# A change to a kernel

A Trainium2 kernel in raw Bass. Each change is traced through the code before it is run; then its result is given, and at the end why.

## The inputs

From the reference program:

~~~python
D_MODEL = 1024
BATCH = 1
SEQ = 256
DEPTH = 1
N_META = 16
D_MIX = D_MODEL
D_HYENA = D_MIX // 2
D_HGRN = D_MIX - D_HYENA
HYENA_ORDER = 2
SHORT_CONV = 3
FILTER_EMB = 33
FILTER_BANDS = (FILTER_EMB - 1) // 2
FILTER_HIDDEN = 64
DECAY_TARGET = 1e-2
FAST_DECAY_PCT = 0.3
SLOW_DECAY_PCT = 1.5
HGRN_HEAD_DIM = 128
HGRN_HEADS = D_HGRN // HGRN_HEAD_DIM
CHUNK = 64
N_GROUPS = 8
EXPERTS_PER_GROUP = 8
N_EXPERTS = N_GROUPS * EXPERTS_PER_GROUP
TOP_K = 2
D_EXPERT = D_MODEL // 2
MOE_BLOCK = 128
D_HYENA_PROJ = (HYENA_ORDER + 1) * D_HYENA
D_HGRN_PROJ = 5 * D_HGRN
D_IN_PROJ = D_HYENA_PROJ + D_HGRN_PROJ
EPS = 1e-6
DEPTH_2 = 2
N_MEM = 256
N_BRANCH = 5
BRANCH_WIDTH = D_MODEL // 2
N_HEADS = 4
HEAD_DIM = BRANCH_WIDTH // N_HEADS
SB_BLOCK = 128
GMLP_BLOCK = 128
GM_GROUPS = 4
CONV_WIDTH = 4
ROPE_BASE = 10000.0
_first_inputs = second_inputs
_narrow_inputs = second_inputs
_drawn_inputs = setup_inputs
def setup_inputs(seed=0):
    out = dict(first_inputs(seed))
    for name, value in second_inputs(seed + 1).items():
        if name != "x":
            out[name + "_2"] = value
    return out
def setup_inputs(seed=0):
    import zlib
    import numpy as np
    out = dict(_drawn_inputs(seed))
    spreads = {}
    factors = {'lb_bwd': 4.615,
     'b_fgate_2': 26.088,
     'hgrn_norm': 3.975,
     'filt_freq': 3.375,
     'hyena_norm': 2.772,
     'norm_ffn': 3.011}
    for name, (base, spread) in spreads.items():
        noise = np.random.default_rng([zlib.crc32(name.encode()), seed]).standard_normal(out[name].shape)
        drawn = base * np.exp(spread * noise) if base else spread * noise
        out[name] = jnp.asarray(drawn.astype(out[name].dtype))
    for name, factor in factors.items():
        out[name] = (out[name] * factor).astype(out[name].dtype)
    return out
~~~

## The kernel

This version passes the check below. Parts that the changes do not touch are left out, as marked.

~~~python
import math
from contextlib import ExitStack
import numpy as np
import concourse.bass as bass
from concourse import mybir
F32 = mybir.dt.float32
I32 = mybir.dt.int32
ALU = mybir.AluOpType
ACT = mybir.ActivationFunctionType
AX = mybir.AxisListType.X
P = 128
D = 1024
KD = D // P
SEQ = 256
META = 16
T = META + SEQ
HALF = D // 2
# ... lines 18 to 27 left out
NE, NG, EPG = 64, 8, 8
CAP = 32
GRP = 4
NGRP = NE // GRP
FE = HALF
LAYERS = 2
NH, HD = 4, 128
# ... lines 35 to 45 left out
WSLOT = 4096
LN_EXP = "natural_log_exp_and_others"
RING = 6
# ... lines 49 to 55 left out
HEAD_SUMS = ((3, 0), (3, 1), (2, 1), (6, 0))
RING2 = 3
SLOT2 = (2, 0, 1)
UNIT_GROUPS = [("gm_v",), ("sb_v",), ("sb_q",), ("sb_k",), ("mem_k",), ("sb_z", "xa_q"), ("mem_v",), ("xa_z",), ("ml_q", "ml_k"),
               ("ml_v",), ("ml_o",), ("ml_z",), ("rt_q", "rt_k"), ("rt_v",), ("gm_u",), ("rt_z", "gm_z")]
MEM_GROUPS = (("mem_k",), ("mem_v",))
ON_TOKENS = ("mem_v", "sb_v", "ml_v", "rt_v", "gm_v")
MERGE_ORDER = (4, 0, 1, 3, 2)
SHARED_W = 28300
class Pack:
    def __init__(self):
        self.parts, self.at, self.n = [], {}, 0
    def add(self, name, a):
        a = np.asarray(a, np.float32)
        full = np.zeros((P, a.shape[1]), np.float32)
        full[: a.shape[0]] = a
        self.at[name] = (self.n, a.shape[1])
        self.parts.append(full)
        self.n += a.shape[1]
    def array(self):
        return np.ascontiguousarray(np.concatenate(self.parts, axis=1))
def tiles_of(a):
    out = np.zeros((3 * P, a.shape[1]), np.float32)
    out[: a.shape[0]] = a
    return out.reshape(3, P, -1).transpose(1, 0, 2).reshape(P, -1)
def shape_constants():
    c = Pack()
    i = np.arange(P)
    c.add("ident", np.eye(P))
    c.add("ones", np.ones((P, P)))
    c.add("before", i[:, None] < i[None, :])
    c.add("notbefore", i[:, None] >= i[None, :])
    c.add("keymask", np.concatenate([i[:, None] < np.arange(SEQ)[None, :], i[:, None] < i[None, :]], axis=1))
    s = np.arange(P)
    t = np.arange(CHH)
    c.add("causal", s[:, None] <= t[None, :])
    c.add("anticausal", s[:, None] >= t[None, :])
    half = HD // 2
    inv = (np.float32(10000.0) ** (-(np.arange(half, dtype=np.float32) / np.float32(half)))).astype(np.float32)
    c.add("inv_freq", np.concatenate([-inv, inv])[:, None])
# ... lines 96 to 101 stand in the diff
    return c
def layer_constants():
    c = Pack()
    i = np.arange(P)
    earlier = np.zeros((P, SEQ))
    earlier[:, :P] = np.where(i[:, None] <= i[None, :], 0.0, -BIG)
    c.add("causal_neg", earlier)
    lg = np.log(1.0 - 2.0 ** (-5.0 - np.arange(NH)))
    weight = np.zeros((P, NH, 3 * P))
    for at, kt, qs in ((0, 0, np.arange(SEQ)), (SEQ, 1, np.arange(P, SEQ))):
        ks = kt * P + i
        age = qs[None, :] - ks[:, None]
        w = np.where((qs // CH)[None, :] >= (ks // CH)[:, None], np.exp(lg[:, None, None] * np.abs(age)[None]) * SCALE, 0.0)
        weight[:, :, at:at + len(qs)] = w.transpose(1, 0, 2)
    c.add("rt_weight", weight.reshape(P, -1))
    return c
def filter_constants():
    c = Pack()
    th = np.pi * (2 * np.arange(NF) + 1) / (2 * T)
    ang = np.arange(T)[:, None] * th[None, :]
    none = np.zeros((T, NFP - NF))
    c.add("cos", tiles_of(np.concatenate([np.cos(ang), none], axis=1)))
    c.add("sin", tiles_of(np.concatenate([np.sin(ang), none], axis=1)))
    icos, isin = np.cos(ang).T / T, np.sin(ang).T / T
    c.add("icos", np.concatenate([icos[0:P], icos[P:2 * P]], axis=1))
    c.add("isin", np.concatenate([isin[0:P], isin[P:2 * P]], axis=1))
    rest = np.zeros((P, T))
    for i, part in enumerate((icos, isin, -icos, isin)):
        rest[32 * i:32 * i + NF - 2 * P] = part[2 * P:]
    c.add("irest", rest)
    return c
def filter_features():
    c = Pack()
    f = np.float32
    pos = np.arange(T, dtype=f)
    t = (pos / f(T - 1)).astype(f)
    bands = np.linspace(1e-4, 15, 16, dtype=f)
    ang = (f(2.0 * math.pi / T) * pos[:, None] * bands[None, :]).astype(f)
# ... lines 140 to 144 left out
def cols(v):
    v = np.asarray(v)
    return v.reshape(-1, P).T
def first_params(a):
# ... lines 149 to 158 left out
    c.add("filt_b1", np.asarray(a["filt_b1"]).T)
    c.add("filt_b2", np.asarray(a["filt_b2"]).T)
    c.add("filt_freq", np.asarray(a["filt_freq"]).T)
    return c
def layer_params(a, l):
# ... lines 164 to 169 left out
    c.add("b_i", np.asarray(a["b_igate_2"][l])[:, None])
    c.add("b_f", np.concatenate([np.zeros(FG, np.float32), np.asarray(a["b_fgate_2"][l])])[:, None])
    return c
class Chain:
    def __init__(self, eng, sem):
        self.eng, self.sem, self.base, self.n = eng, sem, 0, 0
    def tick(self, ins):
        self.n += 1
        ins.then_inc(self.sem, 1)
    def link(self, ins):
        self.tick(ins)
        self.eng.wait_ge(self.sem, self.base + self.n)
    def turn(self, i, per, start):
        self.base, self.n = start + i * per, 0
# ... lines 184 to 201 left out
        last = pe.matmul(out, ones, squares[:, k, :], start=(k == 0), stop=(k == n - 1))
    last.then_inc(done, 1)
def norm_rstd(act, chain, out, total, width, eps, done):
    chain.link(act.activation(out, total, ACT.Ln, bias=eps, scale=1.0 / width))
    act.activation(out, out, ACT.Exp, scale=-0.5).then_inc(done, 1)
def build_program(nc, d, spot):
    with ExitStack() as ctx:
        named = {}
        def sem(name):
            if name not in named:
                named[name] = nc.alloc_semaphore(name)
            return named[name]
        ring = ctx.enter_context(nc.sbuf_tensor("ring", [P, RING, WSLOT], F32))
# ... lines 215 to 217 left out
        ps = ctx.enter_context(nc.psum_tensor("ps", [P, 8, 512], F32))
# ... lines 219 to 221 left out
        param1 = lay.take(sum(w for _, w in spot["first"].values()))
# ... lines 223 to 230 left out
        def C(name, rows=P):
            at, w = spot["shape"][name]
            return const[0:rows, at:at + w]
        def P1(name, i=None, rows=P):
            at, w = spot["first"][name]
            return param1[0:rows, at:at + w] if i is None else param1[0:rows, at + i:at + i + 1]
        ident, ones, eps = C("ident"), C("ones"), C("eps")
# ... lines 238 to 244 left out
        scratch = ring[:, RING - 2:RING, :].rearrange("p a b -> p (a b)")
# ... lines 246 to 249 left out
        assert m2.at <= 2 * WSLOT
# ... lines 251 to 325 left out
        spare = ring[:, RING2:RING, :].rearrange("p a b -> p (a b)")
# ... lines 327 to 351 left out
        assert lw.at <= (RING - RING2) * WSLOT
# ... lines 353 to 359 left out
        assert lw.at <= (RING - RING2) * WSLOT
# ... lines 361 to 382 left out
        def unit_slot(u):
            return ring[:, SLOT2[u % RING2], :]
        def layer_unit(sp, u):
            width = 3072 if any(plan.merge_unit <= u < plan.out_unit for plan in plans) else WSLOT
            sp.dma_start(unit_slot(u)[:, 0:width], d["w_layers"][u, :, 0:width]).then_inc(w3_in[u % RING2], 16)
        def layers_sync(sp):
# ... lines 389 to 392 left out
            for k in range(0, KD, 2):
                sp.wait_ge(sem("x_out"), (LAYERS - 1) * KD + k + 2)
                sp.dma_start(out[:, k:k + 2, :], x_tok[:, k:k + 2, :]).then_inc(sem("out"), 16)
            sp.wait_ge(sem("out"), 16 * KD // 2)
        def layers_pe(pe):
            for plan in plans:
# ... lines 399 to 474 left out
                for hd in range(NH):
# ... lines 476 to 480 left out
                    pe.matmul(bank[:, 0:3 * P], C("notbefore"), sb_sp, start=True, stop=False, skip_group_check=True)
# ... lines 482 to 621 left out
        def layers_act(act):
# ... lines 623 to 625 left out
            for plan in plans:
# ... lines 627 to 629 left out
                def take(name, i, dst, scale=None):
# ... lines 631 to 635 left out
                    ins = act.copy(dst, src) if scale is None else act.mul(dst, src, scale)
                    ins.then_inc(sem(f"job_out{j % 2}"), 1)
# ... lines 638 to 641 left out
                if l == 0:
                    for k in range(KD):
                        act.activation(an[:, k, :], x_tok[:, k, :], ACT.Square, scale=P1("norm_final", k)).then_inc(sem("sq_pre"), 1)
                        act.activation(post_sq[:, k, :], x_tok[:, k, :], ACT.Square).then_inc(sem("sq_last"), 1)
                else:
                    for k in range(KD):
                        act.wait_ge(sem("x_out"), (l - 1) * KD + k + 1)
                        act.mul(x_gain[:, k, :], x_tok[:, k, :], P2(l, "norm_pre", k)).then_inc(sem("x_gain"), 1)
                        act.activation(an[:, k, :], x_tok[:, k, :], ACT.Square).then_inc(sem("sq_pre"), 1)
# ... lines 651 to 657 left out
                norm_rstd(act, lc, rstd[:, 0:SEQ], ps[:, 3, 0:SEQ], D, eps if l else C("eps_squared"), sem("pre_r"))
                if l == 0:
                    norm_rstd(act, lc, esig[:, 0, :], ps[:, 3, SEQ:2 * SEQ], D, eps, sem("final_r"))
# ... lines 661 to 663 left out
                for m in range(2):
                    j = job("gm_v", m)
                    job_done(act, j)
                    ins = act.activation(gm_v[:, m, :], ps[:, bank_of("gm_v", j), :], ACT.Gelu_apprx_tanh, scale=pre_col[:, m:m + 1])
                    ins.then_inc(sem(f"job_out{j % 2}"), 1)
# ... lines 669 to 765 left out
                for half in range(2):
                    act.dma_start(xr(rt_turned)[64 * half:64 * half + 64, :], rt_qk[64 - 64 * half:128 - 64 * half, :]).then_inc(sem("in_turned"), 16)
# ... lines 768 to 797 left out
                norm_rstd(act, lc, rstd[:, 0:SEQ], ps[:, 2, 0:SEQ], D, eps, sem("post_r"))
        def layers_dve(dve):
            vc = Chain(dve, sem("dve_layer_chain"))
            link, tick = vc.link, vc.tick
            link(dve.tensor_scalar(mean_of, ones, 1.0 / P, None, ALU.mult))
            for plan in plans:
# ... lines 804 to 818 left out
                if l == 0:
                    for k in range(KD):
                        dve.tensor_scalar(x_gain[:, k, :], x_tok[:, k, :], P1("norm_final", k), P2(l, "norm_pre", k), ALU.mult, ALU.mult).then_inc(sem("x_gain"), 1)
# ... lines 822 to 826 left out
                for k in range(1, KD):
                    w("sq_pre", KD, k + 1)
                    ins = dve.tensor_tensor(an[:, 0, :], an[:, 0, :], an[:, k, :], ALU.add)
                    if k < KD - 1 or l == 0:
                        link(ins)
                    else:
                        ins.then_inc(sem("pre_sum"), 1)
# ... lines 834 to 838 left out
                link(dve.tensor_scalar(keyneg, C("keymask"), BIG, -BIG, ALU.mult, ALU.add))
# ... lines 840 to 843 left out
                else:
                    dve.wait_ge(sem("final_r"), 1)
                    for k in range(KD):
                        dve.scalar_tensor_tensor(x_tok[:, k, :], x_tok[:, k, :], P1("norm_final", k), esig[:, 0, :], ALU.mult, ALU.mult).then_inc(sem("x_kept"), 1)
# ... lines 848 to 852 left out
                tick(dve.memset(gm_st[:, :, 6:8], 0.0))
                tick(dve.bn_aggr(gm_mv[:, 0, :], gm_st[:, 0, 0:6]))
                dve.bn_aggr(gm_mv[:, 1, :], gm_st[:, 1, 0:6]).then_inc(sem("gm_var"), 1)
                w("in_layer", 32, 32)
                tick(dve.memset(gm_ws[CH:P, :, 0:CH], 0.0))
# ... lines 858 to 860 left out
                link(dve.tensor_tensor(gm_v, gm_v, gm_rows[:, 0, :].unsqueeze(1).to_broadcast([P, 2, HALF]), ALU.mult))
                dve.tensor_tensor(gm_v, gm_v, gm_rows[:, 1, :].unsqueeze(1).to_broadcast([P, 2, HALF]), ALU.add).then_inc(sem("gm_n"), 1)
                w("gm_ps", 1, 1)
                for g in range(4):
                    dve.tensor_tensor(y_all[:, 2, g, :].rearrange("p (n t) -> p n t", n=2), ps[:, 6 + g // 2, (g % 2) * SEQ:(g % 2 + 1) * SEQ].rearrange("p (n t) -> p n t", n=2),
                                      gm_rows[:, 2, g * P:(g + 1) * P].unsqueeze(1).to_broadcast([P, 2, P]), ALU.add).then_inc(sem("gm_mix"), 1)
                def sb_softplus(hd):
                    w("sb_ln", NH, hd + 1)
                    link(dve.scalar_tensor_tensor(sb_sp, sb_z[:, hd % 2, :], 0.0, sb_sp, ALU.max, ALU.add))
                    dve.tensor_tensor(sb_sp, sb_sp, C("keymask"), ALU.mult).then_inc(sem("sb_sp"), 1)
# ... lines 871 to 886 left out
                def xa_max(hd):
                    w("xl_ps", NH, hd + 1)
                    mx = xa_s[:, 2 * hd, 0:2]
                    link(dve.tensor_reduce(mx, ps[:, 2 + hd % 2, :].rearrange("p (s m) -> p s m", s=2), AX, ALU.max))
                    dve.tensor_scalar(mx, mx, -SCALE, None, ALU.mult).then_inc(sem("xa_max"), 1)
                def xa_share(hd):
# ... lines 893 to 896 left out
                    dve.tensor_tensor(p_, p_, sm.unsqueeze(2).to_broadcast([P, 2, SEQ]), ALU.mult).then_inc(sem("xa_p"), 1)
                def convolve(name, hd):
# ... lines 899 to 902 left out
                    for t in range(1, 4):
                        ins = dve.scalar_tensor_tensor(dst, wide[:, i, t:t + SEQ], P2(l, tap, 4 * t + hd), dst, ALU.mult, ALU.add)
                        if i == 7 and t == 3:
                            ins.then_inc(sem("ml_conv"), 1)
                        else:
                            link(ins)
# ... lines 909 to 927 left out
                tick(dve.tensor_tensor(xr(ml_q), xr(ml_q), wide_flat[:, 0:4 * SEQ], ALU.mult))
                link(dve.scalar_tensor_tensor(xr(ml_k), xr(ml_k), SCALE, wide_flat[:, 4 * SEQ:8 * SEQ], ALU.mult, ALU.mult))
                dve.nop().then_inc(sem("ml_qk"), 1)
                def centre_values(name, v, sums, done):
                    for m in range(2):
                        evacuated(dve, job(name, m))
                        heads = v[:, m, :].rearrange("p (h n) -> p h n", h=NH)
                        link(dve.tensor_reduce(sums[:, m, :], heads, AX, ALU.add))
                        dve.scalar_tensor_tensor(heads, sums[:, m, :].unsqueeze(2).to_broadcast([P, NH, HD]), -1.0 / HD, heads, ALU.mult, ALU.add).then_inc(sem(done), 1)
# ... lines 937 to 943 left out
                link(dve.tensor_tensor_scan(g3, C("zeros", 4), g2, 0.0, ALU.add, ALU.add))
                dve.tensor_tensor(g0, g0, g3, ALU.subtract).then_inc(sem("mg_r"), 1)
                w("mg_r", 2, 1)
                link(dve.tensor_tensor_scan(g4, C("zeros", 4), g0, 0.0, ALU.add, ALU.max))
                tick(dve.tensor_scalar(ml_rows[0:4, 0:SEQ], g4, -1.0, None, ALU.mult))
# ... lines 949 to 983 left out
                for i in range(4):
                    t, qk = (v.rearrange("p (h t) -> p h t", t=SEQ)[:, 2 * i:2 * i + 2, :] for v in (xr(rt_turned), rt_qk))
                    tick(dve.tensor_tensor(t, t, rope[:, 0:1, :].to_broadcast([P, 2, SEQ]), ALU.mult))
                    link(dve.tensor_tensor(qk, qk, rope[:, 1:2, :].to_broadcast([P, 2, SEQ]), ALU.mult))
# ... lines 988 to 1028 left out
                for i in range(1, KD):
                    w("post_sq", KD, i + 1)
                    ins = dve.tensor_tensor(post_sq[:, 0, :], post_sq[:, 0, :], post_sq[:, i, :], ALU.add)
                    if i < KD - 1:
                        link(ins)
                    else:
                        ins.then_inc(sem("post_sum"), 1)
                w("post_r", 1, 1)
                for k in range(0, KD, 2):
                    tick(dve.scalar_tensor_tensor(post[:, k, :], post[:, k, :], P2(l, "norm_post", k), rstd[:, 0:SEQ], ALU.mult, ALU.mult))
                    link(dve.scalar_tensor_tensor(post[:, k + 1, :], post[:, k + 1, :], P2(l, "norm_post", k + 1), rstd[:, 0:SEQ], ALU.mult, ALU.mult))
                    for i in (k, k + 1):
                        dve.tensor_tensor(x_tok[:, i, :], x_tok[:, i, :], post[:, i, :], ALU.add).then_inc(sem("x_out"), 1)
# ... lines 1042 to 1049 left out
        m5 = Layout(ring[:, RING - 3, :])
# ... lines 1051 to 1055 left out
        assert m5.at <= WSLOT
# ... lines 1057 to 1064 left out
        xn = e1.take(2, D)
        logits = e1.take(2, NG + NE)
        pick = e1.take(2, NE)
        slot_of = e1.take(2, NE)
        chosen = e1.take(2, NE)
        small = e1.take(24, 16)
        onehot = e1.take(2, P)
        weighted = e1.take(2, P)
        xg = e1.take(KD, P)
        back = e1.take(SEQ)
        gate_e = e1.take(FE)
        mid = e1.take(FE)
        mid_t = e1.take(FE // P, P)
        y_slot = e1.take(D)
        router = Layout(arena, free_at).take(KD, NG + NE)
        assert KD * (NG + NE) <= 3 * NF
        tok_col = rstd[:, SEQ:SEQ + 2]
        assert e1.at == free_at + EXPERT_W, e1.at - free_at
        mem_w_at = SHARED_W - 2 * WSLOT
        assert kept_end <= mem_w_at
        mem_w = [arena[:, mem_w_at + i * WSLOT:mem_w_at + (i + 1) * WSLOT] for i in range(2)]
# ... lines 1086 to 1088 left out
        x_tok = h[:, :, META:T]
# ... lines 1090 to 1097 left out
        def _(sp):
# ... lines 1099 to 1104 left out
            for u, unit in enumerate(UNIT_ORDER):
                if u >= 3:
                    sp.wait_ge(sem("strip"), 4 * (u - 2))
                sp.dma_start(ring[:, SLOT1[u % 3], :], d["w_first"][unit]).then_inc(sem(f"w1_in{u % 3}"), 16)
# ... lines 1109 to 1116 left out
            def expert_unit(v, g, free):
                s = (v + 2) % RING
                sp.wait_ge(sem("unit_free"), free + v + 1)
                src = d["w_experts"][bass.ds(g * 12 + v, 1), :, :].rearrange("a p n -> (a p) n")
                sp.dma_start(ring[:, s, :], src).then_inc(sem(f"w2_in{s}"), 16)
# ... lines 1122 to 1129 left out
            n_rounds = sp.value_load(rounds[0:1, 0:1], min_val=1, max_val=SEQ // CAP)
            with sp.Fori(1, n_rounds * NGRP) as it:
                g = sp.snap(it % NGRP)
                for v in range(12):
                    expert_unit(v, g, it * 12)
            for u in range(RING2):
                sp.wait_ge(sem("unit_free"), n_rounds * (NGRP * 12) + (SLOT2[u] - 2) % RING + 1)
                layer_unit(sp, u)
        @block.tensor
        def _(pe):
            def weights(n):
                if n % 4 == 0:
                    pe.wait_ge(sem(f"w1_in{n // 4 % 3}"), 16 * (n // 12 + 1))
                return ring[:, SLOT1[n // 4 % 3], :].rearrange("p (s k m) -> p s k m", s=4, k=KD)[:, n % 4]
# ... lines 1144 to 1251 left out
            def head_sum(hd):
                bank, half = HEAD_SUMS[hd]
                pe.wait_ge(sem("sq_head"), hd + 1)
                pe.matmul(ps[:, bank, half * SEQ:(half + 1) * SEQ], ones, head_sq[:, hd, :], start=True, stop=True).then_inc(sem("ss_head"), 1)
# ... lines 1256 to 1327 left out
            pe.sem_inc(sem("unit_free"), 4)
# ... lines 1329 to 1331 left out
            def route(c):
                pe.wait_ge(sem("gained"), c + 1)
                for tt in range(2):
                    last = pe.matmul(ps[:, 2, tt * (NG + NE):(tt + 1) * (NG + NE)], an[:, c, tt * P:(tt + 1) * P], router[:, c, :],
                                     start=(c == 0 and tt == 0), stop=(c == KD - 1), skip_group_check=True)
                if c == KD - 1:
                    last.then_inc(sem("logits_ps"), 1)
                for tt in range(2):
                    last = pe.transpose(ps[:, (3, 6, 4, 5)[c // 4 * 2 + tt], c % 4 * P:(c % 4 + 1) * P], an[:, c, tt * P:(tt + 1) * P], ident)
                    if c % 4 == 3:
                        last.then_inc(sem("xn_ps"), 1)
                pe.wait_ge(sem("sq_ffn"), c + 1)
                for tt in range(2):
                    last = pe.matmul(ps[:, 7, tt:tt + 1], out_sq[:, c, tt * P:(tt + 1) * P], ones[:, 0:1],
                                     start=(c == 0 and tt == 0), stop=(c == KD - 1), skip_group_check=True)
                if c == KD - 1:
                    last.then_inc(sem("ss_ffn"), 1)
            for n in range(4, KD):
                if n >= 6:
                    job_evacuated(pe, WOVEN + n - 2)
                for k in range(KD):
                    last = pe.matmul(ps[:, n % 2, 0:SEQ], w_out[n][:, k, :], mixed(k), start=(k == 0), stop=(k == KD - 1))
                last.then_inc(sem("strip"), 1)
                if n == 5:
                    pe.wait_ge(sem("in_router"), 16)
                    pe.wait_ge(sem("rstd_mem"), 1)
                    for c in range(4):
                        route(c)
                if n == 6:
                    route(4)
                if n == 7:
                    for c in range(5, KD):
                        route(c)
                    pe.sem_inc(sem("unit_free"), 2)
            pe.wait_ge(sem("chosen"), 1)
            pe.wait_ge(sem("tok_col"), 1)
            pe.matmul(ps[:, 7, 0:NE], C("before"), chosen[:, 0, :], start=True, stop=True)
            pe.matmul(ps[:, 7, NE:2 * NE], ones, chosen[:, 0, :], start=True, stop=False)
# ... lines 1370 to 1377 stand in the diff
                                         onehot[:, tt, :], start=(tt == 0), stop=(tt == 1))
                last.then_inc(sem("gather_ps"), 1)
# ... lines 1380 to 1388 stand in the diff
                        for e in range(GRP):
                            last = pe.matmul(ps[CAP * e:CAP * (e + 1), v // 4, :], xg[:, (v % 4) * 2 + k, CAP * e:CAP * (e + 1)],
                                             w[:, k, e, :], start=(v % 4 == 0 and k == 0), stop=(v % 4 == 3 and k == 1))
                    last.then_inc(sem("unit_free"), 1)
                    if v == 3 and mem_job is not None:
                        pe.wait_ge(sem("in_mem_w"), 32)
                        pe.wait_ge(sem("mem_t0"), KD)
                        t = mem_w[mem_job // NH].rearrange("p (s k m) -> p s k m", s=4, k=KD)
                        for k in range(KD):
                            if mem_job < NH:
                                last = pe.matmul(ps[:, 6, 0:SEQ], t[:, mem_job, k, :], mem_t0[:, k, :], start=(k == 0), stop=(k == KD - 1))
                            else:
                                m = mem_job - NH
                                last = pe.matmul(ps[:, 6, :], mem_t0[:, k, m * P:(m + 1) * P], t[:, :, k, :], start=(k == 0), stop=(k == KD - 1))
                        last.then_inc(sem("mem_ps"), 1)
                pe.wait_ge(sem("mid"), it + 1)
                if mem_job is not None:
                    pe.wait_ge(sem("mem_kv"), mem_job + 1)
                for c in range(FE // P):
                    last = pe.transpose(ps[:, 6, c * P:(c + 1) * P], mid[:, c * P:(c + 1) * P], ident)
                last.then_inc(sem("mid_ps"), 1)
                pe.wait_ge(sem("mid_t"), it + 1)
# ... lines 1411 to 1427 stand in the diff
            n_rounds = pe.value_load(rounds[0:1, 0:1], min_val=1, max_val=SEQ // CAP)
            with pe.Fori(PEELED, n_rounds * NGRP) as it:
                expert_group(it)
        @block.scalar
        def _(act):
            ac = Chain(act, sem("act_chain"))
            act.preload_act_table_set(LN_EXP)
            act.wait_ge(sem("in_h"), 16)
            norm_squares(act, xr(h), xr(a), sem("sq_mix"))
            act.wait_ge(sem("in_const"), 16)
            act.wait_ge(sem("ss_mix"), 1)
            norm_rstd(act, ac, rstd, ps[:, 3, 0:T], D, eps, sem("rstd_mix"))
            act.wait_ge(sem("hid_arg"), 1)
            act.activation(hid[0:64, :], hid[0:64, :], ACT.Sin).then_inc(sem("hid_act"), 1)
            def log_forget(it):
                hd, bwd, b = it // 2, it % 2, it % 2
                act.activation(f_rel[:, b, :], hg[:, 4 + 4 * bwd + hd, :], ACT.Ln, bias=lb[:, bwd, 0, hd:hd + 1],
                               scale=lb[:, bwd, 1, hd:hd + 1]).then_inc(sem("log_f"), 1)
            def scan_exp(it):
                b = it % 2
                act.wait_ge(sem("cum"), it + 1)
                act.activation(f_q[:, b, :], f_rel[:, b, :], ACT.Exp).then_inc(sem("scan_exp"), 1)
                act.activation(f_kk[:, b, :], f_rel[:, b, :], ACT.Exp, scale=-1.0).then_inc(sem("scan_exp"), 1)
                act.activation(decay[:, b, :], decay[:, b, :], ACT.Exp).then_inc(sem("scan_exp"), 1)
            for n in range(WOVEN + 1):
                j = strip_of(n)
                if j == 1:
                    act.wait_ge(sem("hid_arg"), 2)
                    act.activation(hid[0:64, :], hid[0:64, :], ACT.Sin).then_inc(sem("hid_act"), 1)
                if n == 20:
                    act.wait_ge(sem("strip_out0"), 7)
                    log_forget(0)
                if n == 21:
                    scan_exp(0)
                if n == LEAD:
                    for i in range(10):
                        o, ft, part = i // 5, i % 5 // 2, i % 5 % 2
# ... lines 1465 to 1491 left out
            def head_rstd(hd):
                act.wait_ge(sem("ss_head"), hd + 1)
                bank, half = HEAD_SUMS[hd]
                norm_rstd(act, ac, head_sq[:, hd, :], ps[:, bank, half * SEQ:(half + 1) * SEQ], P, eps, sem("rstd_head"))
# ... lines 1496 to 1547 left out
            norm_rstd(act, ac, hn_mem, ps[:, 7, 0:SEQ], D, eps, sem("rstd_mem"))
            for c in range(KD):
                job_evacuated(act, WOVEN + c)
                act.activation(out_sq[:, c, :], x_tok[:, c, :], ACT.Square).then_inc(sem("sq_ffn"), 1)
            act.wait_ge(sem("ss_ffn"), 1)
            norm_rstd(act, ac, tok_col, ps[:, 7, 0:2], D, eps, sem("tok_col"))
            act.wait_ge(sem("tok_col"), 1)
            for n, bank in enumerate((3, 6, 4, 5)):
                tt, half = n % 2, n // 2
                act.wait_ge(sem("xn_ps"), n + 1)
                act.activation(xn[:, tt, half * 512:(half + 1) * 512], ps[:, bank, :], ACT.Copy, scale=tok_col[:, tt:tt + 1]).then_inc(sem("xn"), 1)
# ... lines 1559 to 1562 left out
            def expert_group(it, mem_job=None):
                act.wait_ge(sem("back_ps"), it + 1)
                act.copy(back, ps[:, 7, 0:SEQ]).then_inc(sem("back"), 1)
                act.wait_ge(sem("unit_free"), it * 12 + 6 + 4)
                act.activation(gate_e, ps[:, 0, :], ACT.Exp, scale=-1.0).then_inc(sem("gate_exp"), 1)
                if mem_job is not None:
                    act.wait_ge(sem("mem_ps"), mem_job + 1)
                    if mem_job < NH:
                        act.copy(mem_k0[:, mem_job, :], ps[:, 6, 0:SEQ]).then_inc(sem("mem_kv"), 1)
                    else:
                        act.copy(mem_v0[:, mem_job - NH, :], ps[:, 6, :]).then_inc(sem("mem_kv"), 1)
                act.wait_ge(sem("mid_ps"), it + 1)
                act.copy(xr(mid_t), ps[:, 6, :]).then_inc(sem("mid_t"), 1)
# ... lines 1576 to 1578 left out
            n_rounds = act.value_load(rounds[0:1, 0:1], min_val=1, max_val=SEQ // CAP)
            with act.Fori(PEELED, n_rounds * NGRP) as it:
                expert_group(it)
        @block.vector
        def _(dve):
            vc = Chain(dve, sem("dve_chain"))
            link, tick = vc.link, vc.tick
# ... lines 1586 to 1637 left out
            link(dve.tensor_scalar(ang, ang, C("inv_freq"), None, ALU.mult))
            for i, turn in ((0, 0.0), (1, 0.25)):
                r = rope[:, i, :]
                link(dve.tensor_scalar(tmp, ang, 0.5 / math.pi, turn, ALU.mult, ALU.add))
# ... lines 1642 to 1645 left out
                link(dve.tensor_scalar(r, r, 2 * math.pi * turn, None, ALU.add))
# ... lines 1647 to 1653 left out
            tick(dve.tensor_scalar(lb[:, :, 1, :], lb[:, :, 0, :], -1.0, 1.0, ALU.mult, ALU.add))
            link(dve.tensor_scalar(lb[:, :, 2, :], lb[:, :, 0, :], -1.0, None, ALU.add))
            dve.wait_ge(sem("filt_ps"), 12)
            def conv_stage(n):
# ... lines 1658 to 1662 left out
                elif k < 4:
# ... lines 1664 to 1678 left out
                    tick(dve.tensor_tensor(yc, uc, kc, ALU.mult))
                    tick(dve.tensor_tensor(t1, us, ks, ALU.mult))
                    tick(dve.tensor_tensor(ys, uc, ks, ALU.mult))
                    link(dve.tensor_tensor(t2, us, kc, ALU.mult))
                    tick(dve.tensor_tensor(yc, yc, t1, ALU.subtract))
# ... lines 1684 to 1704 left out
            def decays(it):
# ... lines 1706 to 1711 left out
                link(dve.tensor_tensor_scan(cum[:, order], C("run"), rel[:, order], 0.0, ALU.mult, ALU.add))
                c3, r3 = cum.rearrange("p (c t) -> p c t", t=CHH), rel.rearrange("p (c t) -> p c t", t=CHH)
                mid_at, end_at = (CHH - 1 - MIDH, 0) if bwd else (MIDH, CHH - 1)
                link(dve.tensor_tensor(r3, c3, c3[:, :, mid_at:mid_at + 1].to_broadcast([P, NCH, CHH]), ALU.subtract))
                from_chunk, to_chunk = (slice(1, NCH), slice(0, NCH - 1)) if bwd else (slice(0, NCH - 1), slice(1, NCH))
                dve.tensor_tensor(decay[:, b, :], r3[:, from_chunk, end_at], c3[:, to_chunk, mid_at], ALU.add).then_inc(sem("cum"), 1)
            def scan_inputs(it):
                hd, bwd, b = it // 2, it % 2, it % 2
                dve.wait_ge(sem("scan_exp"), 3 * it + 3)
                tick(dve.scalar_tensor_tensor(f_q[:, b, :], hg[:, hd, :], lb[:, bwd, 2, hd:hd + 1], f_q[:, b, :], ALU.mult, ALU.mult))
# ... lines 1722 to 1754 left out
            for it in range(2 * NH):
                b = it % 2
                dve.wait_ge(sem("scores_ps"), it + 1)
                mask = C("anticausal" if it % 2 else "causal", CHH).unsqueeze(1).to_broadcast([CHH, NCH, CHH])
# ... lines 1759 to 1770 left out
                for n, i in enumerate(chunks):
                    if n == 0:
                        link(dve.tensor_scalar(st[:, i, :], u[:, i, :], dec[:, i:i + 1], None, ALU.mult))
                    else:
                        link(dve.tensor_tensor(st[:, i, :], st[:, chunks[n - 1], :], u[:, i, :], ALU.add))
                        ins = dve.tensor_scalar(st[:, i, :], st[:, i, :], dec[:, i:i + 1], None, ALU.mult)
                        if n < NCH - 2:
                            link(ins)
                        else:
                            ins.then_inc(sem("state"), 1)
# ... lines 1781 to 1794 left out
            for c in range(KD):
# ... lines 1796 to 1799 left out
                dve.tensor_scalar(an[:, c, :], x_tok[:, c, :], P1("norm_ffn", c), None, ALU.mult).then_inc(sem("gained"), 1)
# ... lines 1801 to 1809 left out
            def bc(v, n):
                return v.to_broadcast([P, 2, n])
            def first_max(values, best, hot, t1):
                link(dve.tensor_reduce(best, values, AX, ALU.max))
                link(dve.tensor_tensor(t1, values, bc(best, 8), ALU.is_ge))
                link(dve.scalar_tensor_tensor(t1, t1, -64.0, eight, ALU.mult, ALU.add))
                link(dve.tensor_reduce(first, t1, AX, ALU.min))
                link(dve.tensor_tensor(hot, t1, bc(first, 8), ALU.is_equal))
            eight = C("eight").unsqueeze(1).to_broadcast([P, 2, 8])
            g_hot, e_sel, e1_hot, e2_hot, t1 = sm(3), sm(4), sm(5), sm(6), sm(8)
            g_max, e1_max, e2_max, second, first, total, top = (sm(i, 1) for i in (0, 1, 9, 7, 10, 11, 3))
            total, w1, w2 = small[:, 22:24, 0:1], small[:, 22:24, 1:2], small[:, 22:24, 2:3]
            dve.wait_ge(sem("logits_ps"), 1)
            link(dve.tensor_copy(xr(logits), ps[:, 2, 0:2 * (NG + NE)]))
            lg, le = logits[:, :, 0:NG], logits[:, :, NG:NG + NE]
            first_max(lg, g_max, g_hot, t1)
            link(dve.tensor_tensor(sm(2), lg, bc(g_max, 8), ALU.subtract))
            link(dve.tensor_tensor(pick.rearrange("p t (g e) -> p t g e", g=NG), le.rearrange("p t (g e) -> p t g e", g=NG),
                                   g_hot.unsqueeze(3).to_broadcast([P, 2, NG, EPG]), ALU.mult))
            for tt in range(2):
                (link if tt else tick)(dve.tensor_reduce(e_sel[:, tt, :], pick[:, tt, :].rearrange("p (g e) -> p e g", g=NG), AX, ALU.add))
            first_max(e_sel, e1_max, e1_hot, t1)
            link(dve.scalar_tensor_tensor(e_sel, e1_hot, -BIG, e_sel, ALU.mult, ALU.add))
            first_max(e_sel, e2_max, e2_hot, t1)
            dve.tensor_tensor(second, e2_max, e1_max, ALU.subtract).then_inc(sem("route_arg"), 1)
            def spread(out, per_expert):
                for tt in range(2):
                    ins = dve.tensor_tensor(out[:, tt, :].rearrange("p (g e) -> p g e", g=NG), g_hot[:, tt, :].unsqueeze(2).to_broadcast([P, NG, EPG]),
                                            per_expert[:, tt, :].unsqueeze(1).to_broadcast([P, NG, EPG]), ALU.mult)
                    (link if tt else tick)(ins)
            link(dve.tensor_tensor(t1, e1_hot, e2_hot, ALU.add))
            spread(chosen, t1)
            dve.nop().then_inc(sem("chosen"), 1)
            dve.wait_ge(sem("route_exp"), 4)
            link(dve.tensor_reduce(total, sm(2), AX, ALU.add))
            link(dve.tensor_scalar(w1, second, 1.0, None, ALU.add))
            link(dve.tensor_tensor(w1, w1, total, ALU.mult))
            link(dve.reciprocal(w1, w1))
            link(dve.tensor_tensor(w2, w1, second, ALU.mult))
            link(dve.tensor_tensor(e1_hot, e1_hot, bc(w1, 8), ALU.mult))
            link(dve.tensor_tensor(e2_hot, e2_hot, bc(w2, 8), ALU.mult))
            link(dve.tensor_tensor(e1_hot, e1_hot, e2_hot, ALU.add))
            spread(pick, e1_hot)
# ... lines 1853 to 1859 stand in the diff
            dve.wait_ge(sem("rounds"), 1)
# ... lines 1861 to 1882 stand in the diff
                    dve.tensor_tensor(gate_e, ps[:, 0, :], gate_e, ALU.mult).then_inc(sem("gated"), 1)
# ... lines 1884 to 1897 stand in the diff
                dve.wait_ge(sem("round_end"), r + 1)
        block_one.close()
        nc.clear_and_free_semaphores(list(named.values()))
        named.clear()
        nc.all_engine_barrier()
        with nc.Block() as block:
            @block.sync
            def _(sp):
                layers_sync(sp)
            @block.tensor
            def _(pe):
                layers_pe(pe)
            @block.scalar
            def _(act):
                layers_act(act)
            @block.vector
            def _(dve):
                layers_dve(dve)
INPUTS = ["const", "fourier", "features", "param1", "filt_w1", "filt_w2", "filt_w3", "h", "w_first", "router",
          "w_experts", "w_mem", "positions", "mem", "w_layers", "param2", "late", "w_if", "gm_ws", "gm_rows"]
def strips(w):
    w = np.asarray(w)
    n = w.shape[1] // P
    return w.reshape(KD, P, n, P).transpose(2, 1, 0, 3).reshape(n, P, KD * P)
def units(s):
    return s.reshape(-1, 4, P, KD * P).transpose(0, 2, 1, 3).reshape(-1, P, WSLOT)
def expert_units(gate, up, down):
# ... lines 1925 to 1931 stand in the diff
    shape, fourier, features, first = shape_constants(), filter_constants(), filter_features(), first_params(a)
    out["const"], out["fourier"], out["features"], out["param1"] = (c.array() for c in (shape, fourier, features, first))
    for n in ("filt_w1", "filt_w2", "filt_w3"):
        out[n] = a[n][0]
    tokens = np.concatenate([a["meta_tokens"], a["x"][0]], axis=0)
    out["h"] = tokens.T.reshape(KD, P, T).transpose(1, 0, 2).reshape(P, KD * T)
    out["w_first"] = np.concatenate([units(strips(a["w_in"][0])), units(strips(a["w_out"][0]))])
    router = np.concatenate([a["w_router_group"][0], a["w_router_expert"][0].reshape(D, NE)], axis=1)
    out["router"] = router.reshape(KD, P, NG + NE).transpose(1, 0, 2).reshape(P, -1)
    out["w_experts"] = expert_units(a["w_gate"][0], a["w_up"][0], a["w_down"][0])
    out["positions"] = a["positions_2"].reshape(SEQ)
    out["mem"] = a["mem_2"][0].T.reshape(KD, P, SEQ).transpose(1, 0, 2).reshape(P, -1)
    params = [layer_params(a, l) for l in range(LAYERS)]
    out["param2"] = np.stack([c.array() for c in params])
    w = HALF
    ml, gates = 4 * w, 9 * w
    gm = gates + 8
    rt, xa, mg = gm + 3 * w, gm + 7 * w, gm + 9 * w
    column = {"xa_q": xa, "xa_z": xa + w}
    column.update({f"sb_{n}": i * w for i, n in enumerate("qkvz")})
    column.update({f"ml_{n}": ml + i * w for i, n in enumerate("qkvoz")})
    column.update({f"gm_{n}": gm + i * w for i, n in enumerate("uvz")})
    column.update({f"rt_{n}": rt + i * w for i, n in enumerate("qkvz")})
    layers, memory = [], []
    for l in range(LAYERS):
        w_in, kv = a["w_in_2"][l], a["w_mem_kv_2"][l]
        parts = []
        for n in (n for group in UNIT_GROUPS for n in group):
            if n in ("mem_k", "mem_v"):
                at = 0 if n == "mem_k" else w
                (parts if l else memory).append(units(strips(kv[:, at:at + w])))
            else:
                parts.append(units(strips(w_in[:, column[n]:column[n] + w])))
        gate = strips(w_in[:, mg:]).reshape(NBR, KD, P, KD * P)
        up = a["w_up_2"][l].reshape(NBR, 4, P, KD, P).transpose(0, 3, 2, 1, 4).reshape(NBR, KD, P, 4 * P)
        pair = np.concatenate([gate, up], axis=3)[list(MERGE_ORDER)].transpose(1, 0, 2, 3).reshape(-1, 2, P, 1536).transpose(0, 2, 1, 3).reshape(-1, P, 3072)
        parts.append(np.concatenate([pair, np.zeros((len(pair), P, WSLOT - 3072), np.float32)], axis=2))
# ... lines 1969 to 1974 left out
    w_if = np.zeros((LAYERS, D, FG + 4), np.float32)
    w_if[:, :, 0:4], w_if[:, :, FG:FG + 4] = a["w_in_2"][:, :, gates:gates + 4], a["w_in_2"][:, :, gates + 4:gates + 8]
    out["w_if"] = w_if.reshape(LAYERS, KD, P, FG + 4).transpose(0, 2, 1, 3).reshape(LAYERS, P, -1)
    out["gm_ws"] = a["gm_ws_2"].transpose(0, 3, 1, 2).reshape(LAYERS, P, -1)
    out["gm_rows"] = np.stack([a["gm_ln_g_2"], a["gm_ln_b_2"], a["gm_bs_2"].reshape(LAYERS, HALF)], axis=1).reshape(LAYERS, -1)
    return out, {"shape": shape.at, "first": first.at, "layer": params[0].at, "late": late.at}
def kernel(**inputs):
    import concourse.bacc as bacc
    from concourse.bass_utils import run_bass_kernel_spmd
    arrays, spot = layout({k: np.asarray(v) for k, v in inputs.items()})
# ... lines 1985 to 1990 left out
    d["out"] = nc.dram_tensor("out", (D, SEQ), F32, kind="ExternalOutput").ap()
    build_program(nc, d, spot)
    r = run_bass_kernel_spmd(nc, [send], core_ids=[0])
    return r.results[0]["out"].T.reshape(1, SEQ, D)
~~~

## The check

Each version is built for the chip and then run in the instruction-level simulator with its race detector on. The run must end, and the outputs must be finite and agree with the reference within bounds. A version can fail by a data race, a semaphore race, a deadlock, NaN or inf, wrong values, a read of memory that it has not written, or a refusal by the build. The simulator fills memory that was never written with NaN and refuses most reads of bytes that still belong to an earlier tile. The race detector takes semaphore waits and drains, with what follows from them, as order. Queue order serves between TensorE's matmuls and transposes, except in the row-tile case below; on another engine it does not order a compute instruction's write after an earlier compute instruction's read, whatever the distance. It also counts as data races, when nothing orders them, two engines on one PSUM bank and 32-partition quadrant, reads included; two matmuls from different row tiles of one tiling mode into one bank and quadrant; and two Pool instructions in which different Q7 cores both read or both write the same 16 partitions, the cores being counted from each operand's start partition. A wait on an engine's compute instruction covers its earlier compute instructions. Most reads of SBUF or PSUM bytes last written under another tensor's name are refused, padding included.

## Change 1, to the kernel above

~~~diff
--- before.py
+++ after.py
@@ -96,6 +96,7 @@
     c.add("run", np.broadcast_to((np.arange(T) % CHH != 0)[None], (P, T)))
     c.add("zeros", np.zeros((4, SEQ)))
     c.add("slots", np.broadcast_to(np.arange(CAP)[None], (P, CAP)))
+    c.add("turn", np.broadcast_to(CAP * (np.arange(NGRP) == NGRP - 1)[None], (P, NGRP)))
     c.add("eight", np.broadcast_to(np.arange(8)[None], (P, 8)))
     c.add("eps", np.full((P, 1), EPS))
     c.add("eps_squared", np.full((P, 1), EPS * EPS))
@@ -1370,8 +1371,16 @@
             pe.matmul(ps[:, 7, NE:2 * NE], C("before"), chosen[:, 1, :], start=False, stop=True)
             pe.matmul(ps[:, 7, 2 * NE:3 * NE], ones, chosen[:, 0, :], start=True, stop=False)
             pe.matmul(ps[:, 7, 2 * NE:3 * NE], ones, chosen[:, 1, :], start=False, stop=True).then_inc(sem("slots_ps"), 1)
+            def scatter(it, q):
+                pe.wait_ge(sem("y_slot"), 4 * it + q + 1)
+                for k in (2 * q, 2 * q + 1):
+                    last = pe.matmul(ps[:, 4 + q, (k % 2) * SEQ:(k % 2 + 1) * SEQ], y_slot[:, k * P:(k + 1) * P], back,
+                                     start=True, stop=True)
+                last.then_inc(sem("scatter_ps"), 1)
             def expert_group(it, mem_job=None):
                 pe.wait_ge(sem("onehot"), it + 1)
+                if mem_job != 0:
+                    pe.wait_ge(sem("scattered"), 4 * it)
                 for k in range(KD):
                     for tt in range(2):
                         last = pe.matmul(ps[:, 4 + k // 4, (k % 4) * P:(k % 4 + 1) * P], xn[:, tt, k * P:(k + 1) * P],
@@ -1380,9 +1389,10 @@
                 for tt in range(2):
                     last = pe.transpose(ps[:, 7, tt * P:(tt + 1) * P], weighted[:, tt, :], ident)
                 last.then_inc(sem("back_ps"), 1)
-                pe.wait_ge(sem("xg"), 2 * it + 2)
                 for v in range(8):
                     s = (v + 2) % RING
+                    if v in (0, 2):
+                        pe.wait_ge(sem("xg"), 2 * it + 1 + v // 2)
                     pe.wait_ge(sem(f"w2_in{s}"), it * 32 + (v // RING + 1) * 16)
                     w = ring[:, s, :].rearrange("p (k e n) -> p k e n", k=2, n=FE)
                     for k in range(2):
@@ -1411,17 +1421,16 @@
                 for v in range(8, 12):
                     s = (v + 2) % RING
                     pe.wait_ge(sem(f"w2_in{s}"), it * 32 + (v // RING + 1) * 16)
-                    w = ring[:, s, :].rearrange("p (e n) -> p e n", n=D)
-                    for half in range(2):
+                    w = ring[:, s, :].rearrange("p (c e n) -> p c e n", c=4, n=SEQ)
+                    q = v - 8
+                    for c in range(4):
                         for e in range(GRP):
-                            last = pe.matmul(ps[CAP * e:CAP * (e + 1), 2 + half, :], mid_t[:, v - 8, CAP * e:CAP * (e + 1)],
-                                             w[:, e, half * 512:(half + 1) * 512], start=(v == 8), stop=(v == 11))
+                            last = pe.matmul(ps[CAP * e:CAP * (e + 1), 2 + q // 2, (q % 2) * SEQ:(q % 2 + 1) * SEQ], mid_t[:, c, CAP * e:CAP * (e + 1)],
+                                             w[:, c, e, :], start=(c == 0), stop=(c == 3))
                     last.then_inc(sem("unit_free"), 1)
-                pe.wait_ge(sem("y_slot"), 2 * it + 2)
-                for k in range(KD):
-                    last = pe.matmul(ps[:, 4 + k // 2, (k % 2) * SEQ:(k % 2 + 1) * SEQ], y_slot[:, k * P:(k + 1) * P], back,
-                                     start=True, stop=True)
-                last.then_inc(sem("scatter_ps"), 1)
+                    if q >= 1:
+                        scatter(it, q - 1)
+                scatter(it, 3)
             for it in range(PEELED):
                 expert_group(it, it)
             pe.wait_ge(sem("rounds"), 1)
@@ -1853,7 +1862,17 @@
             dve.wait_ge(sem("slots_ps"), 1)
             link(dve.scalar_tensor_tensor(xr(slot_of), ps[:, 7, 0:2 * NE], 1.0, xr(chosen), ALU.add, ALU.mult))
             link(dve.tensor_scalar(xr(slot_of), xr(slot_of), -1.0, None, ALU.add))
-            link(dve.tensor_reduce(first[:, 0, :], ps[:, 7, 2 * NE:3 * NE], AX, ALU.max))
+            slots = C("slots").unsqueeze(1).to_broadcast([P, GRP, CAP])
+            def hot(tt):
+                return onehot[:, tt, :].rearrange("p (e s) -> p e s", e=GRP)
+            def of_group(v, tt, g):
+                return v[:, tt, bass.ds(g * GRP, GRP)].unsqueeze(2).to_broadcast([P, GRP, CAP])
+            tick(dve.tensor_reduce(first[:, 0, :], ps[:, 7, 2 * NE:3 * NE], AX, ALU.max))
+            for tt in range(2):
+                (link if tt else tick)(dve.tensor_tensor(hot(tt), slots, of_group(slot_of, tt, 0), ALU.is_equal))
+            for tt in range(2):
+                ins = dve.tensor_tensor(weighted[:, tt, :].rearrange("p (e s) -> p e s", e=GRP), hot(tt), of_group(pick, tt, 0), ALU.mult)
+            ins.then_inc(sem("onehot"), 1)
             link(dve.tensor_scalar(first[:, 0, :], first[:, 0, :], 1.0 / CAP, 0.5 - 0.5 / CAP, ALU.mult, ALU.add))
             link(dve.tensor_scalar(first[:, 0, :], first[:, 0, :], MAGIC, -MAGIC, ALU.add, ALU.add))
             dve.tensor_copy(rounds[:, 0:1], first[:, 0, :]).then_inc(sem("rounds"), 1)
@@ -1861,22 +1880,21 @@
             n_rounds = dve.value_load(rounds[0:1, 0:1], min_val=1, max_val=SEQ // CAP)
             mc = Chain(dve, sem("expert_chain"))
             per = 4
-            slots = C("slots").unsqueeze(1).to_broadcast([P, GRP, CAP])
             with dve.Fori(0, n_rounds) as r:
                 with dve.Fori(0, NGRP) as g:
                     it = dve.snap(r * NGRP + g)
+                    following = dve.snap((g + 1) % NGRP)
                     mc.turn(it, per, 0)
-                    for tt in range(2):
-                        mc.tick(dve.tensor_tensor(onehot[:, tt, :].rearrange("p (e s) -> p e s", e=GRP), slots,
-                                                  slot_of[:, tt, bass.ds(g * GRP, GRP)].unsqueeze(2).to_broadcast([P, GRP, CAP]), ALU.is_equal))
-                    dve.wait_ge(mc.sem, mc.base + mc.n)
-                    for tt in range(2):
-                        ins = dve.tensor_tensor(weighted[:, tt, :].rearrange("p (e s) -> p e s", e=GRP), onehot[:, tt, :].rearrange("p (e s) -> p e s", e=GRP),
-                                                pick[:, tt, bass.ds(g * GRP, GRP)].unsqueeze(2).to_broadcast([P, GRP, CAP]), ALU.mult)
-                    ins.then_inc(sem("onehot"), 1)
                     dve.wait_ge(sem("gather_ps"), it + 1)
                     for j in range(2):
                         dve.tensor_copy(xr(xg[:, 4 * j:4 * j + 4, :]), ps[:, 4 + j, :]).then_inc(sem("xg"), 1)
+                    for tt in range(2):
+                        mc.tick(dve.scalar_tensor_tensor(hot(tt), slots, C("turn")[:, bass.ds(g, 1)], of_group(slot_of, tt, following), ALU.add, ALU.is_equal))
+                    dve.wait_ge(mc.sem, mc.base + mc.n)
+                    dve.wait_ge(sem("back_ps"), it + 1)
+                    for tt in range(2):
+                        ins = dve.tensor_tensor(weighted[:, tt, :].rearrange("p (e s) -> p e s", e=GRP), hot(tt), of_group(pick, tt, following), ALU.mult)
+                    ins.then_inc(sem("onehot"), 1)
                     dve.wait_ge(sem("gate_exp"), it + 1)
                     mc.link(dve.tensor_scalar(gate_e, gate_e, 1.0, None, ALU.add))
                     mc.link(dve.reciprocal(gate_e, gate_e))
@@ -1884,14 +1902,17 @@
                     dve.wait_ge(sem("gated"), it + 1)
                     dve.wait_ge(sem("unit_free"), it * 12 + 6 + 8)
                     dve.tensor_tensor(mid, gate_e, ps[:, 1, :], ALU.mult).then_inc(sem("mid"), 1)
-                    dve.wait_ge(sem("unit_free"), it * 12 + 6 + 12)
-                    for half in range(2):
-                        dve.tensor_copy(y_slot[:, half * 512:(half + 1) * 512], ps[:, 2 + half, :]).then_inc(sem("y_slot"), 1)
                     dve.wait_ge(sem("back"), it + 1)
-                    dve.wait_ge(sem("scatter_ps"), it + 1)
-                    for k in range(0, KD, 2):
-                        dve.tensor_tensor(x_tok[:, k:k + 2, :], x_tok[:, k:k + 2, :], ps[:, 4 + k // 2, :].rearrange("p (k t) -> p k t", k=2),
+                    def add_quarter(q):
+                        dve.wait_ge(sem("scatter_ps"), it * 4 + q + 1)
+                        dve.tensor_tensor(x_tok[:, 2 * q:2 * q + 2, :], x_tok[:, 2 * q:2 * q + 2, :], ps[:, 4 + q, :].rearrange("p (k t) -> p k t", k=2),
                                           ALU.add).then_inc(sem("scattered"), 1)
+                    for q in range(4):
+                        dve.wait_ge(sem("unit_free"), it * 12 + 6 + 9 + q)
+                        dve.tensor_copy(y_slot[:, q * SEQ:(q + 1) * SEQ], ps[:, 2 + q // 2, (q % 2) * SEQ:(q % 2 + 1) * SEQ]).then_inc(sem("y_slot"), 1)
+                        if q >= 1:
+                            add_quarter(q - 1)
+                    add_quarter(3)
                     dve.wait_ge(sem("scattered"), it * 4 + 4)
                     mc.end_turn(per)
                 dve.tensor_scalar(xr(slot_of), xr(slot_of), -float(CAP), None, ALU.add).then_inc(sem("round_end"), 1)
@@ -1925,7 +1946,7 @@
     out = np.empty((NGRP, 12, P, WSLOT), np.float32)
     for i, w in enumerate((gate, up)):
         out[:, 4 * i:4 * i + 4] = np.asarray(w).reshape(NGRP, GRP, 4, 2, P, FE).transpose(0, 2, 4, 3, 1, 5).reshape(NGRP, 4, P, WSLOT)
-    out[:, 8:] = np.asarray(down).reshape(NGRP, GRP, 4, P, D).transpose(0, 2, 3, 1, 4).reshape(NGRP, 4, P, WSLOT)
+    out[:, 8:] = np.asarray(down).reshape(NGRP, GRP, 4, P, 4, SEQ).transpose(0, 4, 3, 2, 1, 5).reshape(NGRP, 4, P, WSLOT)
     return out.reshape(NGRP * 12, P, WSLOT)
 def layout(a):
     out = {}
~~~

### Trace

1. Hunks in order.
   - Constants: `C("turn")`, [128, 16], is 32 in column 15 and 0 elsewhere. `const` grows by 64 bytes per partition.
   - PE: a new `scatter(it, q)` waits on `y_slot`, writes bank 4+q and increments `scatter_ps`. A new wait on `scattered` at 4*it precedes the gather.
   - PE: the `xg` wait splits between v=0 and v=2.
   - PE: down projection by quarters, quarter q into bank 2+q//2, columns (q%2)*256 onward, with scatters interleaved.
   - DVE before the loop: the first `onehot` and `weighted` are built for group 0.
   - DVE in the loop: `following`, `onehot` and `weighted` for the next group, after the `xg` copies.
   - DVE tail: quarter copies into `y_slot` and `add_quarter`.
   - Host: `down` is laid out as (NGRP, q, P, c, e, n).

2. Layout. `reshape(NGRP, GRP, 4, P, 4, SEQ)` has axes (g, e, c, p, q, n), and `transpose(0, 4, 3, 2, 1, 5)` gives (g, q, p, c, e, n). A unit holds 4*4*256 = 4096 = WSLOT floats per partition. The PE views it as `"p (c e n) -> p c e n", c=4, n=SEQ` and uses `w[:, c, e, :]` with `mid_t[:, c, ...]`. Contraction chunk c matches on both sides and q = v-8 selects the output quarter. Values agree.

3. Does the lookahead pick the right slots? At g=0, following=1 and turn=0, so slots are compared with `slot_of` for group 1. At g=7, following=8 with turn 0. At g=15, following=0 and turn=32; `slot_of` has not yet had CAP subtracted, so slots+32 == slot_of equals the test after subtraction. The next round's g=0 consumes that result and prepares group 1 after `round_end` has been waited for. The closing lines are the `following` snap and the `slot_of` subtraction after the inner loop.

4. Are `onehot` and `weighted` overwritten while PE reads them? DVE writes `hot(tt)` after `gather_ps` reaches it+1, whose increment is on the last gather matmul. `weighted` is written after `back_ps` reaches it+1, on the last transpose. For it=0 the values come from the pre-loop code, whose `link` on `hot(1)` orders the read by `weighted`; `pick` was linked in `spread`. The extra `onehot` increment in the final trip has no waiter. The pre-loop bank 7 reduce is ticked and covered by that link before `onehot` is incremented, so PE's write of bank 7 follows it.

5. Chain count. Two ticks for `hot`, a link after `gate_e + 1` and a link after the reciprocal make 4 = `per`. The scalar `C("turn")[:, bass.ds(g, 1)]` is a [P, 1] fp32 operand in SBUF, a form the Trainium skill (VectorE, scalar operands) permits. Its column offset is held in a register. The printed kernel has register-offset tensor operands on DVE but no register-offset scalar, so acceptance by the build is likely, not shown. `const` grows 64 bytes; the allocator total is in omitted lines.

6. Gather against the earlier trip. Gather at it writes banks 4 and 5, and `back` transposes write bank 7. DVE's adds of trip it-1 read banks 4 to 7. `pe.wait_ge(sem("scattered"), 4 * it)` at it=1 waits for 4, at it=20 for 80: all four quarters of every earlier trip. At it=0 there are no earlier trips. That closes it, and also the reuse of banks 0 to 3, since those adds follow DVE's reads there.

7. The split `xg` wait. v=0 uses `xg` chunks 0,1 and v=1 uses 2,3, in the first copy; v=2 waits for 2*it+2 and uses 4,5. While DVE's second copy reads bank 5, PE writes bank 0 (`v // 4` = 0). Separate banks; closed.

8. Scatter banks. Scatter q writes bank 4+q while `add_quarter(q-1)` reads bank 3+q, always a different one. Bank 6 was last read by ACT for `mid_t`, and PE waited on `mid_t`. Bank 7 was read by ACT into `back`; DVE waits `back` at it+1 before the first `y_slot`, and PE waits on `y_slot`. `y_slot` itself is rewritten after the previous trip's `scatter_ps`. Closed.

9. Deadlock. PE order is v=8, v=9, scatter 0, v=10, scatter 1, v=11, scatter 2, scatter 3. DVE order is copy 0, copy 1, add 0, copy 2, add 1, copy 3, add 2, add 3. Copy q needs unit 8+q, scatter q needs copy q, add q needs scatter q. At it=0, copy 0 waits `unit_free` 15, copy 3 waits 18. No cycle exists.

10. Banks 2 and 3 by quarter. Does PE still write a bank when DVE begins to read it? Take it=0.
    - v=8, q=0: matmuls into `ps[CAP * e:CAP * (e + 1), 2 + q // 2, (q % 2) * SEQ:...]` = bank 2, columns 0:256, all four quadrants. The last one makes `unit_free` 15.
    - `if q >= 1` is false, so PE goes straight to v=9. Its only wait is `w2_in5`, for the weights.
    - v=9, q=1: 16 matmuls into bank 2, columns 256:512, all four quadrants.
    - DVE on `unit_free` ≥ 0*12+6+9 = 15 runs `dve.tensor_copy(y_slot[:, 0:256], ps[:, 2, 0:256])`, reading bank 2 on all partitions.

11. Could something order these two? PE's first `y_slot` wait is in `scatter(it, 0)`, placed after the v=9 matmuls. DVE's wait at 15 does not cover v=9, which increments to 16. `w2_in5` comes from SP, whose load for v=9 waits for `unit_free`, not for this DVE read. No chain runs from the copy to the v=9 matmuls or back. Disjoint columns do not help: the Trainium skill (PSUM, bank collisions) states that TensorE writes and VectorE reads in one bank and quadrant collide at any address. The check counts it as a race.

12. The second pair. v=10 writes bank 3, columns 0:256, and copy 2 waits for `unit_free` 17. PE then runs `scatter(0, 1)`, which waits for `y_slot` 2, not 3, and proceeds to v=11 in bank 3. Copy 2 reads bank 3 unordered with v=11. Copy 1 is different: it reads bank 2 while PE moves to scatter bank 4 and v=10 bank 3, so no fault arises there.

13. `start=True` at c=0 of q=1 clears bits of bank 2, but quarter 0's accumulation is finished and only bits are cleared, so values stand. The fault is therefore one of ordering alone. It is met in the first expert trip and recurs in every one. A build refusal over the register-offset scalar is the lesser possibility. The forecast is a data race on PSUM bank 2 between the v=9 matmuls and the first quarter copy.

Verdict before the run: it fails with a data race (chance of passing: 4 in 100).

### Result

The version failed with a data race.

~~~text
PsumBankConflict: PSUM bank conflict (core 0): PE WRITE(ps) and the earlier DVE READ(ps) both use PSUM bank 2, partitions 0-31, and nothing orders them: the earlier instruction is DVE instruction #368 and engine PE is only synchronized with DVE instructions through #367.
Prior Instruction I-3703 : DVE TensorCopy wait:S[unit_free]>=R[DVE_tmp_3700] out=[dt.float32@arena_set+13290:[[28300, 128], [1, 256]]] in=[dt.float32@ps_set+1024:[[4096, 128], [1, 256]]]  update:S[y_slot]++1
Current Instruction I-1310 :  PE Matmult wait:S[w2_in5]>=32 out=[dt.float32@ps_set+1280:[[4096, 32], [1, 256]]] in=[dt.float32@ring_set+20480:[[24576, 128], [1, 256]], dt.float32@arena_set+12778:[[28300, 128], [1, 32]]] start_tensor_calc=True stop_tensor_calc=False tile_size=(128, 32) tile_position=(0, 0) 
~~~

## Trying a fix

Steps 10 and 11 found it: I-3703 is the DVE copy of quarter 0, and I-1310, waiting only `w2_in5` ≥ 32, is the first v=9 matmul, both on bank 2. Step 12's bank 3 pair needs the same cure: a separate, already free bank per quarter.

~~~diff
--- before.py
+++ after.py
@@ -1426,5 +1426,5 @@
                     for c in range(4):
                         for e in range(GRP):
-                            last = pe.matmul(ps[CAP * e:CAP * (e + 1), 2 + q // 2, (q % 2) * SEQ:(q % 2 + 1) * SEQ], mid_t[:, c, CAP * e:CAP * (e + 1)],
+                            last = pe.matmul(ps[CAP * e:CAP * (e + 1), q, 0:SEQ], mid_t[:, c, CAP * e:CAP * (e + 1)],
                                              w[:, c, e, :], start=(c == 0), stop=(c == 3))
                     last.then_inc(sem("unit_free"), 1)
@@ -1910,5 +1910,5 @@
                     for q in range(4):
                         dve.wait_ge(sem("unit_free"), it * 12 + 6 + 9 + q)
-                        dve.tensor_copy(y_slot[:, q * SEQ:(q + 1) * SEQ], ps[:, 2 + q // 2, (q % 2) * SEQ:(q % 2 + 1) * SEQ]).then_inc(sem("y_slot"), 1)
+                        dve.tensor_copy(y_slot[:, q * SEQ:(q + 1) * SEQ], ps[:, q, 0:SEQ]).then_inc(sem("y_slot"), 1)
                         if q >= 1:
                             add_quarter(q - 1)
~~~

Copy q now reads bank q while PE may write bank q+1 or scatter banks 4 to 7. Banks 0 and 1 are free for v=8 and v=9: PE's wait on `mid` follows the `gate_exp`, `gated` and `mid` reads. Before the next trip, `scatter(it, 3)` has waited for all four copies. No count or space changes. The remaining risk is a fault in later trips, such as in the lookahead, that the first stop hid; reading finds none. Chance of passing: 90 in 100.

The patched version passed the check.

The passing run confirms that one bank per quarter removes both collisions, on banks 2 and 3, and that no later fault showed; the patched version was not run on a chip. It cures the fault: no wait is added, and the quarter copies may still overlap the next quarter's matmuls. It gives up only the idleness of banks 0 and 1 in this phase. Both edited lines belong together and were tested together.

## Why change 1 failed

The deciding rule is in the check and on the Trainium skill's PSUM page: a TensorE write and a VectorE read in one bank and quadrant collide even at disjoint columns. Before the change, DVE waited for `unit_free` at +12, after the whole down projection, before any copy. A chip can meet this fault whenever the two accesses overlap in time: the page reports error 1004 and mostly wrong data for colliding reads (not run here).

The trace in hindsight. Steps 10 and 11 decided it and hold. Step 12's second pair was also real by the code, though the run stopped before it; in the patched version v=11 writes bank 3 while copy 2 reads bank 2. The passing build, which keeps `C("turn")[:, bass.ds(g, 1)]`, settles step 5's doubts about the register-offset scalar and the allocator total in omitted lines. The run also supports steps 2, 3 and 9 on layout, lookahead and deadlock, and step 6's wait on `scattered`, which still guards the reuse of banks across trips.

To carry over. When a single evacuation at the end of a PSUM result is split into pieces that overlap the next matmuls, check for each piece that every matmul which the copy's own wait does not cover, and which PE can issue before a wait that covers that copy, uses another bank or another 32-partition quadrant, not merely other columns.
